# A change to a kernel

A Trainium2 kernel in raw Bass. Each change is traced through the code before it is run; then its result is given, and at the end why.

## The inputs

From the reference program:

~~~python
D_MODEL = 1024
BATCH = 1
SEQ = 2048
DEPTH = 1
GRID_W = 64
CTX_LEN = 256
D_MIX = D_MODEL
D_CONF = D_MIX // 4
D_SC = D_MIX // 4
GLA_HEADS = 4
GLA_DK = D_MIX // 4 // GLA_HEADS
GLA_DV = D_MIX // 2 // GLA_HEADS
GLA_RANK = 16
GLA_TAU = 16.0
GLA_CHUNK = 32
CONF_K = 31
SC_K = 3
N_EXPERTS = 16
EC_FACTOR = 2
D_EXPERT = D_MODEL
EPS = 1e-6
CONF_IN = 2 * D_CONF
GLA_QK = GLA_HEADS * GLA_DK
GLA_V = GLA_HEADS * GLA_DV
SC_IN = 3 * D_SC
OFF_Q = CONF_IN
OFF_K = OFF_Q + GLA_QK
OFF_V = OFF_K + GLA_QK
OFF_AF = OFF_V + GLA_V
OFF_AB = OFF_AF + GLA_RANK
OFF_R = OFF_AB + GLA_RANK
OFF_SC = OFF_R + GLA_V
D_IN = OFF_SC + SC_IN
SPLITS = [OFF_Q, OFF_K, OFF_V, OFF_AF, OFF_AB, OFF_R, OFF_SC]
kernel_name = 'hybrid_conformer_gla_shortconv_ec_moe_dit'
_drawn_inputs = setup_inputs
def setup_inputs(seed: int = 0) -> dict:
    key = jax.random.key(seed)
    ks = jax.random.split(key, 32)
    f32 = jnp.float32
    nrm = lambda k, shape, scale: jax.random.normal(k, shape, f32) * scale
    L = DEPTH
    return {
        'x': nrm(ks[0], (BATCH, SEQ, D_MODEL), 1.0),
        'c': nrm(ks[1], (BATCH, D_MODEL), 1.0),
        'ctx': nrm(ks[2], (BATCH, CTX_LEN, D_MODEL), 1.0),
        'c_ctx': nrm(ks[3], (D_MODEL,), 1.0),
        'ada_w': nrm(ks[4], (L, D_MODEL, 6 * D_MODEL), 0.5 * D_MODEL ** -0.5),
        'ada_b': nrm(ks[5], (L, 6 * D_MODEL), 0.02),
        'norm1_w': 1.0 + nrm(ks[6], (L, D_MODEL), 0.02),
        'norm2_w': 1.0 + nrm(ks[7], (L, D_MODEL), 0.02),
        'w_in': nrm(ks[8], (L, D_MODEL, D_IN), D_MODEL ** -0.5),
        'conf_dw_w': nrm(ks[9], (L, CONF_K, D_CONF), CONF_K ** -0.5),
        'conf_dw_b': nrm(ks[10], (L, D_CONF), 0.02),
        'conf_ln_w': 1.0 + nrm(ks[11], (L, D_CONF), 0.02),
        'conf_ln_b': nrm(ks[12], (L, D_CONF), 0.02),
        'gla_wa_f': nrm(ks[13], (L, GLA_RANK, GLA_QK), GLA_RANK ** -0.5),
        'gla_ba_f': nrm(ks[14], (L, GLA_QK), 0.02),
        'gla_wa_b': nrm(ks[15], (L, GLA_RANK, GLA_QK), GLA_RANK ** -0.5),
        'gla_ba_b': nrm(ks[16], (L, GLA_QK), 0.02),
        'gla_gn_w': 1.0 + nrm(ks[17], (L, GLA_V), 0.02),
        'sc_w': nrm(ks[18], (L, SC_K, D_SC), SC_K ** -0.5),
        'sc_b': nrm(ks[19], (L, D_SC), 0.02),
        'w_out': nrm(ks[20], (L, D_MIX, D_MODEL), D_MIX ** -0.5),
        'router_w': nrm(ks[21], (L, D_MODEL, N_EXPERTS), D_MODEL ** -0.5),
        'exp_w1': nrm(ks[22], (L, N_EXPERTS, D_MODEL, D_EXPERT), D_MODEL ** -0.5),
        'exp_w3': nrm(ks[23], (L, N_EXPERTS, D_MODEL, D_EXPERT), D_MODEL ** -0.5),
        'exp_w2': nrm(ks[24], (L, N_EXPERTS, D_EXPERT, D_MODEL), D_EXPERT ** -0.5),
        'final_norm_w': 1.0 + nrm(ks[25], (D_MODEL,), 0.02),
    }
def setup_inputs(seed=0):
    import zlib
    import numpy as np
    out = dict(_drawn_inputs(seed))
    spreads = {}
    factors = {'ctx': 6.679,
     'c_ctx': 8.0,
     'norm1_w': 6.098,
     'norm2_w': 23.129,
     'conf_dw_b': 64.0,
     'conf_ln_w': 200.0,
     'conf_ln_b': 200.0,
     'gla_wa_f': 3.759,
     'gla_ba_f': 64.0,
     'gla_wa_b': 2.969,
     'gla_ba_b': 64.0,
     'gla_gn_w': 64.0,
     'sc_b': 64.0,
     'final_norm_w': 22.204}
    for name, (base, spread) in spreads.items():
        noise = np.random.default_rng([zlib.crc32(name.encode()), seed]).standard_normal(out[name].shape)
        drawn = base * np.exp(spread * noise) if base else spread * noise
        out[name] = __import__('jax').numpy.asarray(drawn.astype(out[name].dtype))
    for name, factor in factors.items():
        out[name] = (out[name] * factor).astype(out[name].dtype)
    return out
~~~

## The kernel

This version passes the check below. Parts that the changes do not touch are left out, as marked.

~~~python
import math
from contextlib import ExitStack
import concourse.bass as bass
from concourse import mybir
F32 = mybir.dt.float32
F32R = mybir.dt.float32r
BF16 = mybir.dt.bfloat16
F16 = mybir.dt.float16
I32 = mybir.dt.int32
U32 = mybir.dt.uint32
ALU = mybir.AluOpType
ACT = mybir.ActivationFunctionType
AX = mybir.AxisListType
P = 128
D = 1024
KD = D // P
L = 2048
LC = 256
LT = L + LC
NT = L // P
# ... lines 21 to 25 left out
HEADS = 4
DK = 64
DV = 128
# ... lines 29 to 50 left out
    def sb(name, shape, dt=F32):
        return stack.enter_context(nc.sbuf_tensor(name, shape, dt))
# ... lines 53 to 69 left out
def phase_project(nc, v, sem, block, low, top, tail):
# ... lines 71 to 76 left out
    NE_TILES = 3
# ... lines 78 to 85 left out
    tile_at = {col: i for i, (col, _) in enumerate(tiles)}
# ... lines 87 to 96 left out
    slot_of = {u: k % NS for k, u in enumerate(staged)}
    use_of = {u: k // NS for k, u in enumerate(staged)}
# ... lines 99 to 117 left out
        return parts[j][1] > 0
    def lat_before(j):
        return sum(lat(x) for x in range(j))
    LAT_ONLY = ("q1_decay", "k1_decay", "q4_decay", "mid", "kc", "k1", "q1", "q4x", "q4p")
    EXPS = ("abs", "exp", "log", "k3_decay", "fac", "q1_decay", "k1_decay", "q4_decay")
    PRODUCTS = ("a", "sums", "marks", "end", "gsum", "mid", "k3x", "k3p", "kc", "k1", "q1", "q4x", "q4p")
    def steps(names, j):
        return [n for n in names if lat(j) or n not in LAT_ONLY]
    def through(names, j, name):
        return sum(len(steps(names, x)) for x in range(j)) + steps(names, j).index(name) + 1
    def lat_ahead(j):
        return max((x for x in range(j) if lat(x)), default=-1)
    groups = [[2 * g, 2 * g + 1] for g in range(9)]
    NK = len(groups) * KD
    NFIRST, NX, NPIECE = 8, 6, 24
    k_steps = {(u, k): [] for u in range(NEARLY) for k in range(KD)}
    turned_by = []
    for a in range(len(AREAS)):
        for m in range(2 * KD if a + 1 < len(AREAS) else 0):
            at = a * NE_TILES * KD + m * 20 // (2 * KD)
            k_steps[at // KD, at % KD].append(KD + 2 * KD * a + m)
    for u in range(NEARLY):
        turned_by.append((turned_by[-1] if u else KD) + sum(len(k_steps[u, k]) for k in range(KD)))
    F, B = slice(0, DK), slice(DK, P)
    taps = [CONF_K // 2] + [t for t in range(CONF_K) if t != CONF_K // 2]
    g_tiles, a_tiles = ([i for i, (_, kind) in enumerate(tiles) if kind == k] for k in "ga")
    conv_start = [first[a_tiles[0]] + 5, first[a_tiles[1]] + 5]
    conv_stop = [first[g_tiles[1]] + 1, LAST - 3]
    NPAIR = L // P + 2
    NSTEP = L // P
    with ExitStack() as st:
        sb, _ = alloc(nc, st)
        zbuf, acc = sb("zbuf", [P, L]), sb("acc", [P, L])
        zone = nc.sbuf_base
        kd, qd, vt = sb("kd", [P, NB]), sb("qd", [P, NB]), sb("vt", [P, NB])
        ke, bs, dm, q1, kc, q4, kp = (sb(n, [P, NB]) for n in ("ke", "bs", "dm", "q1", "kc", "q4", "kp"))
        ktok, vtok, ust = (sb(n, [P, 4, P]) for n in ("ktok", "vtok", "ust"))
        pt, ost = sb("pt", [P, 4, P]), sb("ost", [P, NB])
        wab, af = sb("wab", [P, 2, P]), sb("af", [P, NB])
        begin, m_up = sb("begin", [P, NB], BF16), sb("m_up", [P, P])
        lnq = sb("lnq", [P, 1])
        mg, gsum = sb("mg", [P, 2, NB // CH]), sb("gsum", [P, NB // P])
# ... lines 160 to 166 stand in the diff
        v.state = [nc.alloc_sbuf_tensor_at(f"state{g}", [P, NPAIR, DV], F32, offset=top + g * NPAIR * DV * 4)
                   for g in range(HEADS)]
        def at(name, shape, offset, dt=F32):
            return nc.alloc_sbuf_tensor_at(name, shape, dt, offset=offset)
        AREA = KD * NB * 4
        adaw = [at(f"adaw{i}", [P, KD, 256], low + int(off * AREA)) for i, off in enumerate((2, 2.5, 6, 6.5, 3, 3.5))]
        mrow, junk = at("mrow", [P, 2, 256], low + 7 * AREA), at("junk", [P, D], low + 7 * AREA + AREA // 2)
        swide, pick2 = at("swide", [P, KD, 32], low + AREA), at("pick2", [P, 2], low + AREA + KD * P)
        wraw2 = at("wraw2", [P, KD, P], low + AREA + 2 * KD * P)
        xb = [at(f"xb{i}", [P, D], zone + i * D * 4) for i in range(NX)]
        hf = [at(f"hf{i}", [P, 2 * P], zone + NX * D * 4 + i * D) for i in range(4)]
        madd = [at("madd", [P, D], zone + NX * D * 4), xb[5]]
        spare = zone + (NX + 1) * D * 4
        wa_hi, wa_lo = (at(f"wa_{n}", [P, KD, 32], spare + i * D, F32R) for i, n in enumerate(("hi", "lo")))
        m16, a16, m8, a8 = (at(n, [16, P], spare + i * P * 4) for i, n in enumerate(("m16", "a16", "m8", "a8")))
        m8, a8 = m8[0:8, :], a8[0:8, :]
        raw_rows = v.aff[:, :, :].rearrange("p t e -> p (t e)")
        crow, vrow = raw_rows[0:2 * KD, 0:P], raw_rows[:, P:2 * P]
        n8, mcol = raw_rows[0:8, 0:P], raw_rows[:, P:P + 24]
# ... lines 186 to 192 stand in the diff
            "w_loaded", "w_hi_ready", "w_lo_ready", "multiplied", "act_read", "gate_ready", "z_ready", "tap_added",
            "conv_stored", "cleared", "filled", "cut", "mask_ready", "wab_loaded0", "wab_loaded1", "a_loaded",
            "k_loaded", "q_loaded", "v_loaded",
            "logits_ready", "head_exps", "head_products", "v_turned",
            "k_turned", "v_read", "k_read", "updated", "u_read", "forward_ready", "u_stored", "q4p_stored", "scores_ready",
            "early_copied", "late_copied", "masked", "outputs_ready", "o_read", "o_stored", "rows_loaded",
            "rows_link", "rows_ready", "rows_stored",
            "c_loaded", "c_turned", "vectors_loaded", "constants_set", "vectors_ready", "silu_exp_ready", "silu_ready",
            "vectors_turned", "ada_multiplied", "ada_read", "mod_turned", "mod_ready", "squares_ready", "roots_ready",
            "wide_ready", "x_log_ready", "x_normal", "x_turned", "h_ready", "h_hi_ready", "h_lo_ready", "dve_link", "piece_added", "pieces_summed",
            "mods_read", "mods_turned")}
        ada_loaded, x_loaded = [sem(f"a_ada{i}") for i in range(6)], [sem(f"a_x{i}") for i in range(NX)]
        stage_stored = [sem(f"b_st{i}") for i in range(NS)]
        state_loaded = [sem(f"b_s{g}") for g in range(HEADS)]
        backward = [sem(f"b_bw{g}") for g in range(HEADS)]
        v.done = {"multiplied": (S["multiplied"], NU), "act_read": (S["act_read"], act_reads(NU - 1)),
                  "z_ready": (S["z_ready"], dve_reads(NU - 1)), "o_stored": (S["o_stored"], 16 * 4 * HEADS),
                  "q4p_stored": (S["q4p_stored"], 16 * 4 * HEADS), "conv_stored": (S["conv_stored"], 32),
                  "rows_stored": (S["rows_stored"], 32), "u_read": (S["u_read"], NJ), "forward_ready": (S["forward_ready"], forward_steps(NJ - 1)),
                  "a_ready": (S["head_products"], through(PRODUCTS, NJ - 1, "a")),
      "k_read": (S["k_read"], NJ), "o_read": (S["o_read"], 4 * HEADS),
                  "logits_ready": (S["logits_ready"], NJ)}
        for r in range(1, 9):
            v.done[f"area{r}"] = (S["multiplied"], LAST + r)
        v.state_loaded, v.backward = [(s, 32) for s in state_loaded], [(s, NSTEP) for s in backward]
        v.stage_done = {r: [(s, 16 * sum(x == i for u, x in slot_of.items() if u < LAST + r))
                            for i, s in enumerate(stage_stored)] for r in range(9)}
        def wait(eng, s, value):
            if value > 0:
                eng.wait_ge(S[s], value)
        def ch3(ap, c=CH):
            return ap.rearrange("p (c t) -> p c t", t=c)
        def wait_stored(eng, i):
            upto = max(last_of[:i + 1])
            for slot in range(NS):
                n = sum(slot_of[u] == slot for u in staged if u <= upto)
                if n:
                    eng.wait_ge(stage_stored[slot], 16 * n)
        def wait_exps(eng, j, name):
            if j >= 0:
                eng.wait_ge(S["head_exps"], through(EXPS, j, name))
        def wait_products(eng, j, name):
# ... lines 235 to 249 left out
        vectors = [
# ... lines 251 to 262 left out
            (vrow[R_AB:R_AB + 16, :], by_row(v.ada_b[0, 0:2 * D])),
# ... lines 264 to 271 left out
        def _(sp):
# ... lines 273 to 278 left out
            def gate_weights(h):
                if h >= 2:
                    sp.wait_ge(S["logits_ready"], 5 * (h - 1))
                for f, (wa, ba) in enumerate(((v.gla_wa_f, v.gla_ba_f), (v.gla_wa_b, v.gla_ba_b))):
# ... lines 283 to 334 left out
            def piece(d):
# ... lines 336 to 340 left out
                sp.dma_start(xb[d % 5][:, :], v.ada_w[0, k * P:(k + 1) * P, (2 + j) * D:(3 + j) * D]
# ... lines 342 to 375 left out
            for tile, src in ((a16[:, :], v.ada_b[0, 2 * D:4 * D]), (a8, v.ada_b[0, 4 * D:5 * D]), (n8, v.norm2_w[0])):
                sp.dma_start(tile, by_row(src)).then_inc(S["rows_loaded"], 16)
            for u in range(NSLOT):
# ... lines 379 to 387 left out
                if u == 23:
                    sp.wait_ge(S["rows_ready"], 2)
                    sp.dma_start(by_row(v.modrows[0:2 * D]), m16[:, :]).then_inc(S["rows_stored"], 16)
                    sp.dma_start(by_row(v.modrows[2 * D:3 * D]), m8).then_inc(S["rows_stored"], 16)
# ... lines 392 to 404 left out
        def _(pool):
            def store(u):
                i, n = units[u]
                _, tok, w = area(n)
                col = tiles[i][0]
                pool.wait_ge(S["act_read"], act_reads(u))
                pool.dma_start(v.uT[col:col + width(i), tok:tok + w], stage[slot_of[u]][0:width(i), 0:w]
# ... lines 412 to 446 left out
        def _(act):
# ... lines 448 to 534 left out
            def square(i):
                act.wait_ge(x_loaded[i % NX], 16 * (i // NX + 1))
                wait(act, "squares_ready", i)
                nc.scalar.activation(junk[:, :], xb[i % NX][:, :], ACT.Square,
                                     accum_out=ssq[:, i:i + 1]).then_inc(S["squares_ready"], 1)
            def root(g):
                c = slice(2 * g, 2 * g + 2)
                act.wait_ge(S["squares_ready"], 2 * g + 2)
                nc.scalar.activation(msq[:, c], ssq[:, c], ACT.Ln, bias=v.epsc[:, :], scale=1.0 / D
                                     ).then_inc(S["x_log_ready"], 1)
                act.wait_ge(S["x_log_ready"], g + 1)
                nc.scalar.activation(rst[:, c], msq[:, c], ACT.Exp, scale=-0.5).then_inc(S["roots_ready"], 1)
            def normal(i):
                act.wait_ge(S["roots_ready"], i // 2 + 1)
                nc.scalar.activation(xb[i % NX][:, :], xb[i % NX][:, :], ACT.Copy, scale=rst[:, i:i + 1]
# ... lines 550 to 828 left out
        def _(pe):
# ... lines 830 to 845 left out
            def turn_rows(n):
# ... lines 847 to 850 left out
                for t, i in enumerate(groups[g]):
# ... lines 852 to 895 left out
            def scores(j):
# ... lines 897 to 902 left out
                for t in range(4):
                    o = slice(t * P, (t + 1) * P)
                    for early, (half, bk) in enumerate(((F, bsf), (B, bsb))):
# ... lines 906 to 908 left out
                for t in range(4):
                    for early, (half, bk) in enumerate(((F, bsf), (B, bsb))):
# ... lines 911 to 971 left out
def tail_stage(nc, v, sem, low, high):
    NBK, TILES = L // NB, NB // P
    HALF = D // 2
# ... lines 975 to 977 left out
    def place(start):
        at = [start]
        def take(name, shape, dt=F32):
            tile = nc.alloc_sbuf_tensor_at(name, shape, dt, offset=at[0])
            at[0] += -(-math.prod(shape[1:]) * 4 // 32) * 32
            return tile
        return take, at
    if True:
        AREA = KD * NB * 4
        def area(n, part):
            return place(low + (4 * part + n) * AREA)[0]
# ... lines 989 to 991 left out
        wo_hi, wo_lo = ([area(1 + i, part)(f"{n}{i}", [P, 4, D], F32R) for i in range(2)]
                        for part, n in enumerate(("wo_hi", "wo_lo")))
        raw = [area(1 + i, 1)(f"wo_raw{i}", [P, 4, D]) for i in range(2)]
# ... lines 995 to 998 left out
        mb, h2t = take("mb", [P, 3, D]), take("h2t", [P, KD, P])
        take, at = place(high + HEADS * (L // P + 2) * DV * 4)
# ... lines 1001 to 1004 left out
        v.rows_at = at[0]
        xt, h2 = [take(f"xt{i}", [P, D]) for i in range(2)], [take(f"h2{i}", [P, D]) for i in range(2)]
        v.short_at = at[0]
# ... lines 1008 to 1010 left out
        ssq, lns, rst = (take("o_" + n, [P, NT]) for n in ("ssq", "lns", "rst"))
        nmax, esum, erec = (take("o_" + n, [P, NT]) for n in ("nmax", "esum", "erec"))
        assert at[0] <= nc.sbuf_usable_end
# ... lines 1014 to 1018 left out
        S = {n: sem("d_" + n) for n in (
            "ones_set", "conv_loaded", "query_loaded0", "query_loaded1", "query_ahead0", "query_ahead1", "gate_loaded0", "gate_loaded1", "short_loaded",
            "w_loaded0", "w_loaded1", "w_hi_ready", "w_lo_ready",
            "mean_ready", "centred", "squares_ready", "squares_summed", "log_ready", "root_ready", "scaled",
            "inter_ready", "added", "gated", "silu_ready", "short_product", "short_link", "short_ready",
            "mods_loaded", "router_loaded", "x_loaded0", "x_loaded1",
# ... lines 1025 to 1100 left out
        def sync_body(sp):
            done(sp, "multiplied", "rows_stored")
            block_in(sp, 1)
            sp.dma_start(mb[:, :, :], v.modrows.rearrange("(j n) -> j n", n=D).partition_broadcast(P)
# ... lines 1105 to 1355 left out
        def scalar_body(act):
# ... lines 1357 to 1365 left out
            def row_root(t):
                c = slice(t, t + 1)
                act.wait_ge(S["x2_ready"], 2 * t + 2)
                nc.scalar.activation(h2[t % 2][:, :], xt[t % 2][:, :], ACT.Square, accum_out=ssq[:, c]
                                     ).then_inc(S["row_squares"], 1)
                act.wait_ge(S["row_squares"], t + 1)
                nc.scalar.activation(lns[:, c], ssq[:, c], ACT.Ln, bias=v.epsc[:, :], scale=1.0 / D
                                     ).then_inc(S["row_log"], 1)
                act.wait_ge(S["row_log"], t + 1)
                nc.scalar.activation(rst[:, c], lns[:, c], ACT.Exp, scale=-0.5).then_inc(S["row_root"], 1)
# ... lines 1376 to 1502 left out
        def vector_body(dve):
# ... lines 1504 to 1522 left out
            def normal(t):
                dve.wait_ge(S["row_root"], t + 1)
                nc.vector.scalar_tensor_tensor(h2[t % 2][:, :], xt[t % 2][:, :], rst[:, t:t + 1], mb[:, 2, :],
# ... lines 1526 to 1571 left out
def route_stage(nc, v, sem, low, high):
# ... lines 1573 to 1579 left out
    def place(start):
        at = [start]
        def take(name, shape, dt=F32, size=4):
            tile = nc.alloc_sbuf_tensor_at(name, shape, dt, offset=at[0])
            at[0] += -(-math.prod(shape[1:]) * size // 32) * 32
            return tile
        return take, at
    if True:
        AREA = KD * NB * 4
        take, at = place(high)
        adaw = [take(f"r_adaw{i}", [P, KD, 256]) for i in range(4)]
        silu_c, bias2 = take("silu_c", [P, KD, P]), take("bias2", [P, D])
        pick, lanes = take("pick", [P, SUB, P], F16, 2), take("lanes", [P, SUB, P], F16, 2)
        apart, apart8 = take("apart", [P, P], I32), take("apart8", [P, P], I32)
        same, same8 = take("same", [P, P], BF16, 2), take("same8", [P, P])
        onesb, before, far = (take(n, [P, P], BF16, 2) for n in ("onesb", "before", "far"))
        begin = take("r_begin", [P, NE, NT], BF16, 2)
        steps16, steps_high = take("steps16", [P, SUB, GE], F16, 2), take("steps_high", [P, SUB, GE], F16, 2)
        token = take("token", [P, NT])
        steps_of, quarter = take("steps_of", [P, ROUNDS + 1, 4], I32), take("quarter", [P, 4], I32)
        row, row8, row16 = take("row", [P, 1], I32), take("row8", [P, 1], I32), take("row16", [P, 1])
        base, cand, inc, step = take("base", [P, 4], I32), take("cand", [P, 4], I32), take("inc", [P, 1]), take("step", [P, 1], I32)
        part_count, got = take("part_count", [P, 3], BF16, 2), take("got", [P, 3])
        assert at[0] <= v.rows_at
        take, at = place(v.short_at)
        afft, over, thr_wide = take("afft", [P, 2 * P]), take("over", [P, 3, 2 * P], BF16, 2), take("thr_wide", [P, P])
        above, eq, cum_above, cum_eq = (take(n, [P, NE, NT], BF16, 2) for n in ("above", "eq", "cum_above", "cum_eq"))
        assert at[0] <= v.short_at + 3 * (NB + 2) * 4
        take, at = place(low + 6 * AREA + 4096 * 1)
        hot_high, hot_low, hot_token = (take(n, [P, 2 * NT, SUB, GE], F16, 2) for n in ("hot_high", "hot_low", "hot_token"))
        slot_above, slot = take("slot_above", [P, NE, NT]), take("slot", [P, NE, NT])
        high16, low16 = take("high16", [P, NT, NE], F16, 2), take("low16", [P, NT, NE], F16, 2)
        found = take("found", [P, 2, SUB, GE], F16, 2)
        assert at[0] <= high
        bgate = [v.bank[5], v.bank[7]]
        bcnt, babove, bthr, beq, btok, bfound = (v.bank[i] for i in (0, 1, 2, 3, 4, 6))
        S = {n: sem("r_" + n) for n in (
            "apart_ready", "row_ready", "quarter_ready", "steps_made", "mask8_ready", "scan_set", "steps_set", "lanes_ready",
            "before_ready", "far_ready", "same_ready",
            "aff_turned", "aff_stored", "silu_ready", "bias_loaded", "parts_counted", "counts_summed", "thr_spread", "thr_turned",
            "masks_ready", "scans_ready", "above_ranked", "ties_ranked", "above_read", "hot_low_ready", "low_weighted",
            "tokens_placed", "hot_high_ready", "blocks_ready", "found_ready", "list_ready", "gate_ready",
            "pick_far", "pick_ready", "dve_link")}
# ... lines 1623 to 1628 stand in the diff
            return bank[:, 0:NT * NE].rearrange("p (e t) -> p e t", t=NT)
        def gate_loads(sp):
            for i in range(4):
                o = 5 * D + i * 256
                sp.dma_start(adaw[i][:, :, :], v.ada_w[0, :, o:o + 256].rearrange("(k p) n -> p k n", p=P)
                             ).then_inc(ada_loaded[i], 16)
            sp.dma_start(bias2[:, :], v.ada_b[0, 5 * D:].partition_broadcast(P)).then_inc(S["bias_loaded"], 16)
        def first_expert(sp):
            for key in RAW_ORDER:
                load_expert(sp, v, 0, key)
        def weights_out(sp):
            sp.dma_start(v.aff_rows.rearrange("(t p) e -> p t e", p=P), v.aff[:, :, :]).then_inc(S["aff_stored"], 16)
        def masks(pool):
            pool.iota(apart[:, :], pattern=[[1, P]], base=P, channel_multiplier=-1).then_inc(S["apart_ready"], 1)
            pool.iota(row[:, :], pattern=[[0, 1]], base=0, channel_multiplier=1).then_inc(S["row_ready"], 1)
            pool.iota(quarter[:, :], pattern=[[1, 4]], base=0, channel_multiplier=0).then_inc(S["quarter_ready"], 1)
            pool.wait_ge(S["quarter_ready"], 1)
            for i in range(ROUNDS):
                pool.tensor_scalar(steps_of[:, i, :], quarter[:, :], float(1 << (28 - 2 * i)), None, ALU.mult
                                   ).then_inc(S["steps_made"], 1)
            pool.memset(steps_of[:, ROUNDS, :], 0).then_inc(S["steps_made"], 1)
            pool.memset(onesb[:, :], 1.0).then_inc(S["scan_set"], 1)
            pool.memset(before[:, :], 1.0).then_inc(S["scan_set"], 1)
            pool.memset(begin[:, :, :], 1.0).then_inc(S["scan_set"], 1)
            pool.wait_ge(S["scan_set"], 3)
            pool.memset(begin[:, :, 0:1], 0.0).then_inc(S["scan_set"], 1)
            pool.affine_select(out=before[:, :], in_=before[:, :], compare_op=ALU.is_gt, fill=0.0, base=0,
                               pattern=[[1, P]], channel_multiplier=-1).then_inc(S["before_ready"], 1)
        def tables(pool):
            pool.iota(steps16[:, :, :], pattern=[[1, SUB], [0, GE]], base=0, channel_multiplier=0,
                      allow_small_or_imprecise_dtypes=True).then_inc(S["steps_set"], 1)
            pool.iota(steps_high[:, :, :], pattern=[[SUB, SUB], [0, GE]], base=int(HALF_WAY) - FAR, channel_multiplier=0,
                      allow_small_or_imprecise_dtypes=True).then_inc(S["steps_set"], 1)
            pool.iota(token[:, :], pattern=[[P, NT]], base=0, channel_multiplier=1,
                      allow_small_or_imprecise_dtypes=True).then_inc(S["steps_set"], 1)
            pool.iota(lanes[:, :, :], pattern=[[-1, SUB], [1, P]], base=0, channel_multiplier=0,
                      allow_small_or_imprecise_dtypes=True).then_inc(S["lanes_ready"], 1)
        def wide_silu(act):
            nc.scalar.activation(silu_c[:, :, :], v.scol[:, :, 0:1].to_broadcast([P, KD, P]), ACT.Copy
                                 ).then_inc(S["silu_ready"], 1)
            nc.scalar.activation(far[:, :], v.ident[:, :], ACT.Copy, scale=float(-FAR)).then_inc(S["far_ready"], 1)
        def same_masks(dve):
# ... lines 1671 to 1693 left out
        def emit(block):
            @block.tensor
            def _(pe):
# ... lines 1697 to 1751 left out
                last.then_inc(S["list_ready"], 1)
# ... lines 1753 to 1770 left out
            def _(dve):
# ... lines 1772 to 1807 left out
                for i, (src, cum) in enumerate(((above, cum_above), (eq, cum_eq))):
# ... lines 1809 to 1832 left out
                dve.wait_ge(S["blocks_ready"], 1)
                nc.vector.tensor_tensor(found[:, :, :, :].rearrange("p g b e -> p g (b e)"),
                                        bfound[:, 0:2 * P].rearrange("p (g c) -> p g c", g=2),
                                        same8[:, :].unsqueeze(1).to_broadcast([P, 2, P]), ALU.mult
                                        ).then_inc(S["found_ready"], 1)
                dve.wait_ge(S["gate_ready"], 1)
                dve.wait_ge(S["bias_loaded"], 16)
                def gate_rows(i):
                    c = slice(i * 512, (i + 1) * 512)
                    return nc.vector.tensor_tensor(v.gate2[:, c], bgate[i][:, :], bias2[:, c], ALU.add)
                gate_rows(0)
                dve.wait_ge(S["list_ready"], 1)
                for s, bank in enumerate((btok, bcnt)):
                    nc.vector.tensor_scalar(v.gidx[s][:, :], bank[:, 0:1], 0.0, None, ALU.add
                                            ).then_inc(v.s_gather_index, 1)
                for s, bank in enumerate((btok, bcnt)):
                    nc.vector.tensor_copy(v.tok[:, :, s], bank[:, 0:NE])
                link(gate_rows(1))
        route = Env()
        route.gate_loads, route.first_expert, route.weights_out, route.masks, route.tables = (
            gate_loads, first_expert, weights_out, masks, tables)
        route.wide_silu, route.same_masks, route.turn_weights, route.gate, route.emit = (
            wide_silu, same_masks, turn_weights, gate, emit)
        return route
RAW_ORDER = [(0, 0), (1, 0), (0, 1), (1, 1), (2, 0), (2, 1)]
def load_expert(sp, v, e, key):
    m, a = key
    one = bass.ds(e, 1)
    if m < 2:
        w = (v.exp_w1, v.exp_w3)[m]
        src = w[0, one, :, a * 512:(a + 1) * 512].rearrange("o (k p) n -> p (o k) n", p=P)
    else:
        src = v.exp_w2[0, one, a * 512:(a + 1) * 512, :].rearrange("o (k p) n -> p (o k) n", p=P)
    sp.dma_start(v.raw[key][:, :, :], src).then_inc(v.s_raw[key], 16)
def phase_experts(nc, v, sem, block, start):
    NI, NR = 24, 4
    FD = KD
    with ExitStack() as st:
        _, ps = alloc(nc, st)
        at = [start]
        def sb(name, shape, dt=F32):
            tile = nc.alloc_sbuf_tensor_at(name, shape, dt, offset=at[0])
# ... lines 1875 to 1887 stand in the diff
        yo = [sb(f"yo{i}", [P, D]) for i in range(2)]
        pause = sb("epause", [P, 2])
# ... lines 1890 to 1896 stand in the diff
        bh = [ps(f"bh{i}", [P, 512]) for i in range(2)]
        bt = [ps(f"ebt{i}", [P, 512]) for i in range(2)]
        by = [ps(f"eby{i}", [P, 512]) for i in range(4)]
        S = {n: sem("e_" + n) for n in (
            "w_hi_ready", "w_lo_ready", "item_multiplied", "silu_ready", "hidden_ready", "hidden_hi_ready",
            "hidden_lo_ready", "turned", "x_hi_ready", "x_lo_ready", "y_ready", "gathered0", "gathered1",
            "scattered0", "scattered1", "scatter_over", "gates_loaded0", "gates_loaded1", "scatter_index_ready",
            "pause_set", "carried", "weight_loaded", "squares_ready", "row_ready", "rows_stored", "sum_ready",
            "row_log_ready", "row_root_ready", "last_summed", "picked_ready", "picked_stored", "ident_ready", "dve_link")}
        S["gather_index_ready"] = v.s_gather_index
        rows_loaded = [sem(f"e_rows{g}") for g in range(5)]
        ROW_GROUPS = ((0, 3), (3, 7), (7, 11), (11, 15), (15, 16))
        last_item = {(0, 0): 6, (1, 0): 7, (0, 1): 14, (1, 1): 15, (2, 0): 19, (2, 1): 23}
        def wait(eng, s, value):
            if not isinstance(value, int) or value > 0:
                eng.wait_ge(s, value)
        def item_slot(n):
            return (n % 2, n // 2 // 4) if n < 16 else (2, (n - 16) // 4)
        def item_src(n):
            t = raw[item_slot(n)]
            return t[:, :, (n // 2 % 4) * P:(n // 2 % 4 + 1) * P] if n < 16 else t[:, (n - 16) % 4, :]
        def item_dst(buf, n):
            ap = buf[n % NR][:, :]
            return ap.rearrange("p (k c) -> p k c", k=KD) if n < 16 else ap
        def group(t):
            return next(g for g, (first, end) in enumerate(ROW_GROUPS) if first <= t < end)
        def rows(t):
            g = group(t)
            if g == 0:
                return spare[t][:, :]
            i = t - ROW_GROUPS[g][0]
            return raw[RAW_ORDER[g - 1]][:, 2 * i:2 * i + 2, :].rearrange("p a b -> p (a b)")
        def loop(eng, body):
            body(0, True, False)
            with eng.Fori(1, NE - 1) as e:
                body(e, False, False)
            body(NE - 1, False, True)
        if True:
            @block.sync
            def _(sp):
                with sp.Fori(1, NE) as e:
                    for key in RAW_ORDER:
# ... lines 1939 to 1942 left out
                for g, (first, end) in enumerate(ROW_GROUPS):
# ... lines 1944 to 2007 left out
            def _(pe):
# ... lines 2009 to 2019 left out
                def down(f, s, half):
                    c, w, n = slice(s * P, (s + 1) * P), slice(half * 512, (half + 1) * 512), 16 + f
                    return mm3(nc, by[2 * s + half][:, :], ht_hi[:, f, c], ht_lo[:, f, c],
                               shi[n % NR][:, w], slo[n % NR][:, w], start=(f == 0), stop=(f == FD - 1))
                def body(e, first, last_e):
                    pe.wait_ge(S["x_lo_ready"], e * 4 + 4)
                    for f in range(FD):
                        wait(pe, S["hidden_ready"], e * FD + (f - 1))
                        for m in range(2):
                            n = 2 * f + m
                            pe.wait_ge(S["w_lo_ready"], e * NI + (n + 1))
                            for k in range(KD):
                                c = slice(k * P, (k + 1) * P)
                                last = mm3(nc, bh[f % 2][:, m * CAP:(m + 1) * CAP], shi[n % NR][:, c], slo[n % NR][:, c],
# ... lines 2034 to 2038 left out
                    for f in range(FD - NR if last_e else FD):
# ... lines 2040 to 2051 left out
                    if last_e:
                        for s in range(2):
                            for f in range(FD - NR, FD):
# ... lines 2055 to 2068 left out
            def _(act):
                def split(e, n):
# ... lines 2071 to 2073 left out
                    wait(act, S["item_multiplied"], e * NI + (n - NR + 1))
                    nc.scalar.activation(item_dst(shi, n), item_src(n), ACT.Copy).then_inc(S["w_hi_ready"], 1)
# ... lines 2076 to 2087 left out
                def squares(first, end):
                    for t in range(first, end):
# ... lines 2090 to 2092 left out
                        nc.scalar.activation(junk[:, :], rows(t), ACT.Square, accum_out=ssq[:, t:t + 1]
                                             ).then_inc(S["squares_ready"], 1)
                def root(first, end):
                    c = slice(first, end)
                    act.wait_ge(S["squares_ready"], end)
                    nc.scalar.activation(msq[:, c], ssq[:, c], ACT.Ln, bias=v.epsc[:, :], scale=1.0 / D
                                         ).then_inc(S["row_log_ready"], 1)
                    n_logs[0] += 1
                    act.wait_ge(S["row_log_ready"], n_logs[0])
                    nc.scalar.activation(rst[:, c], msq[:, c], ACT.Exp, scale=-0.5).then_inc(S["row_root_ready"], 1)
                n_logs = [0]
                def body(e, first, last):
                    for f in range(FD + 1):
                        if not (first and f < NR // 2):
                            split(e, 2 * f)
                            if last and f >= 5:
                                squares(2 * f - 8, 2 * f - 6)
                            split(e, 2 * f + 1)
                        if last and f == 4:
                            squares(0, 2)
                        if f:
                            silu(e, f - 1)
                            hid_hi(e, f - 1)
                    if last:
                        split(e, 18)
                        split(e, 19)
                        nc.scalar.preload_act_table_set("natural_log_exp_and_others")
                        root(4, 10)
                        split(e, 20)
                        squares(10, 11)
                        split(e, 21)
                        squares(11, 12)
                        split(e, 22)
                        squares(12, 13)
                        split(e, 23)
                        squares(13, 16)
                        root(10, 16)
                    else:
                        for j in range(0, 4, 2):
                            tok_hi(e + 1, j)
                            tok_hi(e + 1, j + 1)
                            split(e, 18 + j)
                            split(e, 19 + j)
                        split(e, 22)
                        split(e, 23)
# ... lines 2138 to 2143 stand in the diff
                loop(act, body)
                for s in range(2):
                    act.wait_ge(S["sum_ready"], s + 1)
                    act.wait_ge(S["squares_ready"], NT + s)
                    nc.scalar.activation(junk[:, :], yo[s][:, :], ACT.Square, accum_out=ssq[:, NT + s:NT + s + 1]
                                         ).then_inc(S["squares_ready"], 1)
                    root(NT + s, NT + s + 1)
            @block.vector
            def _(dve):
                link = linker(dve, S["dve_link"])
                def split(e, n):
                    dve.wait_ge(S["w_hi_ready"], e * NI + (n + 1))
                    nc.vector.tensor_tensor(item_dst(slo, n), item_src(n), item_dst(shi, n), ALU.subtract
                                            ).then_inc(S["w_lo_ready"], 1)
                def hid(e, f):
                    dve.wait_ge(S["silu_ready"], e * FD + (f + 1))
                    nc.vector.tensor_tensor(hft[f % 2][:, :], sil[f % 2][:, :], bh[f % 2][:, CAP:2 * CAP], ALU.mult
                                            ).then_inc(S["hidden_ready"], 1)
                def hid_lo(e, f):
                    dve.wait_ge(S["hidden_hi_ready"], e * FD + (f + 1))
                    nc.vector.tensor_tensor(ht_lo[:, f, :], hft[f % 2][:, :], ht_hi[:, f, :], ALU.subtract
                                            ).then_inc(S["hidden_lo_ready"], 1)
                def tok_lo(e, j):
                    s, k0 = j // 2, 4 * (j % 2)
                    dve.wait_ge(S["x_hi_ready"], e * 4 + (j + 1))
                    nc.vector.tensor_tensor(xt_lo[:, k0:k0 + 4, s * P:(s + 1) * P],
                                            bt[j % 2][:, :].rearrange("p (k c) -> p k c", c=P),
                                            xt_hi[:, k0:k0 + 4, s * P:(s + 1) * P], ALU.subtract).then_inc(S["x_lo_ready"], 1)
                def index(dst, e, s, signal):
                    nc.vector.tensor_scalar(dst[s][:, :], v.tok[:, :, s][:, bass.ds(e, 1)], 0.0, None, ALU.add
                                            ).then_inc(signal, 1)
                def roots(first, end):
                    c = slice(first, end)
                    dve.wait_ge(S["squares_ready"], end)
                    link(nc.vector.tensor_scalar(msq[:, c], ssq[:, c], 1.0 / D, EPS, ALU.mult, ALU.add))
                    rsqrt(nc, link, rst[:, c], msq[:, c], nt[:, c])
                def normal(first, end):
                    if first == 0:
                        dve.wait_ge(S["weight_loaded"], 16)
                    for t in range(first, end):
                        if t >= 4:
                            dve.wait_ge(S["row_root_ready"], 1 if t < 10 else 2)
                        nc.vector.scalar_tensor_tensor(rows(t), rows(t), rst[:, t:t + 1], fw[:, :],
# ... lines 2187 to 2199 left out
                def finished(s):
                    dve.wait_ge(S["row_root_ready"], 3 + s)
                    nc.vector.scalar_tensor_tensor(yo[s][:, :], yo[s][:, :], rst[:, NT + s:NT + s + 1], fw[:, :],
# ... lines 2203 to 2212 left out
                def body(e, first, last):
# ... lines 2214 to 2216 left out
                    for f in range(FD + 1):
                        if not (first and f < NR // 2):
# ... lines 2219 to 2245 left out
                        normal(8, 9)
                        split(e, 23)
                        normal(9, 11)
                        picked(0)
                        normal(11, 13)
                        finished(0)
                        normal(13, 16)
                        picked(1)
                        finished(1)
                    else:
                        for j in range(0, 4, 2):
                            tok_lo(e + 1, j)
                            tok_lo(e + 1, j + 1)
                            split(e, 18 + j)
                            split(e, 19 + j)
                        split(e, 22)
                        split(e, 23)
                for n in range(NR):
                    split(0, n)
                for j in range(4):
                    tok_lo(0, j)
                loop(dve, body)
def trunk_kernel(nc, v):
    in_use = []
    v.prep, v.intra, v.upd, v.modrows = (nc.dram_tensor(n, shape, F32, kind="Internal").ap() for n, shape in (
        ("prep", (HEADS, P, L)), ("intra", (HEADS, P, L)), ("upd", (HEADS, P, L // P + 2, DV)), ("modrows", (3 * D,))))
    v.aff_rows = v.accT[0:NE, :].rearrange("a (b e) -> (a b) e", e=NE)
    def sem(name):
        in_use.append(nc.alloc_semaphore(name=name))
        return in_use[-1]
    with ExitStack() as keep:
        sb, ps = alloc(nc, keep)
        v.ident = sb("ident", [P, P])
        v.epsc = sb("epsc", [P, 1])
        v.vcol_at = -(-nc.sbuf_base // 32) * 32
        v.vcol = sb("vcol", [P, P])
        v.scol = sb("scol", [P, KD, 2])
        v.shift1, v.scale1 = sb("shift1", [P, 2, KD]), sb("scale1", [P, 2, KD])
        v.pair_decay = sb("pair_decay", [P, HEADS, L // P + 2])
        v.aff = sb("aff", [P, NT, NE])
        v.tok = sb("tok", [P, NE, 2])
        low = nc.sbuf_base
# ... lines 2288 to 2293 stand in the diff
                with ExitStack() as cst:
                    csb, _ = alloc(nc, cst)
                    v.hc_hi, v.hc_lo = csb("hc_hi", [P, KD, LC], F32R), csb("hc_lo", [P, KD, LC], F32R)
                tail = tail_stage(nc, v, sem, low, high)
                n_tail = len(in_use)
                phase_project(nc, v, sem, block, low, high, tail)
                project = in_use[n_tail:]
                def recycle():
                    nc.clear_and_free_semaphores(project)
                    v.s_raw = {k: sem(f"e_raw{k[0]}{k[1]}") for k in RAW_ORDER}
                    v.s_gather_index = sem("e_gather_index_ready")
                    v.route = route_stage(nc, v, sem, low, high)
                v.recycle = recycle
                v.gate2 = nc.alloc_sbuf_tensor_at("gate2", [P, D], F32, offset=low)
                v.raw = {(m, a): nc.alloc_sbuf_tensor_at(f"raw{m}{a}", [P, KD, 512] if m < 2 else [P, 4, D], F32,
                                                         offset=low + D * 4 + i * KD * 512 * 4)
                         for i, (m, a) in enumerate(RAW_ORDER)}
                v.gidx = [nc.alloc_sbuf_tensor_at(f"gidx{s}", [P, 1], U32, offset=nc.sbuf_usable_end // 32 * 32 - 64 + 32 * s)
                          for s in range(2)]
                tail.emit(block)
                v.route.emit(block)
            phase_experts(nc, v, sem, block, low + D * 4 + len(RAW_ORDER) * KD * 512 * 4)
_INS = ['x', 'c', 'ctx', 'c_ctx', 'ada_w', 'ada_b', 'norm1_w', 'norm2_w', 'w_in', 'conf_dw_w', 'conf_dw_b',
        'conf_ln_w', 'conf_ln_b', 'gla_wa_f', 'gla_ba_f', 'gla_wa_b', 'gla_ba_b', 'gla_gn_w', 'sc_w', 'sc_b',
        'w_out', 'router_w', 'exp_w1', 'exp_w3', 'exp_w2', 'final_norm_w']
_OUTS = [((1, 2048, 1024), 'float32')]
_SCRATCH = {'mods': (2, 5 * D), 'uT': (D_IN, LT), 'accT': (2 * P, L), 'oT': (HEADS * DV, L), 'h2d': (L, D), 'x2d': (L, D)}
def kernel(**inputs):
    import numpy as _np
    import concourse.bacc as _bacc
    from concourse import mybir as _mybir
    from concourse.bass_utils import run_bass_kernel_spmd as _run
    nc = _bacc.Bacc("TRN2", target_bir_lowering=False, num_devices=1)
    arrays, v = {}, Env()
    for name in _INS:
        a = _np.ascontiguousarray(inputs[name])
        arrays[f"in_{name}_dram"] = a
        v.__dict__[name] = nc.dram_tensor(f"in_{name}_dram", a.shape, _mybir.dt.from_np(a.dtype),
                                          kind="ExternalInput").ap()
    for name, shape in _SCRATCH.items():
        v.__dict__[name] = nc.dram_tensor(name, shape, _mybir.dt.float32, kind="Internal").ap()
    for i, (shape, dtype) in enumerate(_OUTS):
# ... lines 2336 to 2341 left out
~~~

## The check

Each version is built for the chip and then run in the instruction-level simulator with its race detector on. The run must end, and the outputs must be finite and agree with the reference within bounds. A version can fail by a data race, a semaphore race, a deadlock, NaN or inf, wrong values, a read of memory that it has not written, or a refusal by the build. The simulator fills memory that was never written with NaN and refuses most reads of bytes that still belong to an earlier tile. The race detector takes semaphore waits and drains, with what follows from them, as order. Queue order serves between TensorE's matmuls and transposes, except in the row-tile case below; on another engine it does not order a compute instruction's write after an earlier compute instruction's read, whatever the distance. It also counts as data races, when nothing orders them, two engines on one PSUM bank and 32-partition quadrant, reads included; two matmuls from different row tiles of one tiling mode into one bank and quadrant; and two Pool instructions in which different Q7 cores both read or both write the same 16 partitions, the cores being counted from each operand's start partition. A wait on an engine's compute instruction covers its earlier compute instructions. Most reads of SBUF or PSUM bytes last written under another tensor's name are refused, padding included.

## Change 1, to the kernel above

~~~diff
--- before.py
+++ after.py
@@ -160,7 +160,7 @@
         fac_k, fac_q = sb("fac_k", [P, NB // P, 2]), sb("fac_q", [P, NB // P, 2])
         one = sb("one", [P, 1])
         wraw = sb("wraw", [P, KD, P])
-        gap = sb("gap", [P, 8])
+        gap = sb("gap", [P, 56])
         whi = [sb(f"whi{i}", [P, KD, P], F32R) for i in range(2)]
         wlo = [sb(f"wlo{i}", [P, KD, P], F32R) for i in range(2)]
         stage = [sb(f"stage{i}", [P, NB]) for i in range(NS)]
@@ -186,7 +186,8 @@
         small = v.pair_decay[:, :, :].rearrange("p h c -> p (h c)")
         st1, st2 = small[:, 0:16], small[:, 16:32]
         modt = small[:, 32:64].rearrange("p (s j) -> p s j", s=2)
-        ssq, msq, rst = (sb(n, [P, 18]) for n in ("ssq", "msq", "rst"))
+        ssq, rst = (sb(n, [P, 18]) for n in ("ssq", "rst"))
+        msq = v.tok[:, :, :].rearrange("p e s -> p (e s)")[:, 0:18]
         bank, (zb, bvk, bu, bsf, bsb) = v.bank[0:NBANK], v.bank[NBANK:8]
         tpb = [zb, bvk, bu, bsf]
         S = {n: sem("b_" + n) for n in (
@@ -1623,6 +1624,7 @@
         ada_loaded = [sem(f"r_ada{i}") for i in range(4)]
         v.aff_stored = S["aff_stored"]
         v.hot_free = (S["blocks_ready"], 1)
+        v.found_free = (S["list_ready"], 1)
         def by_half(ap):
             return ap.rearrange("p t (g e) -> p (t g) e", e=GE)
         def ranked(bank):
@@ -1875,13 +1877,18 @@
             at[0] += -(-math.prod(shape[1:]) * 4 // 32) * 32
             return tile
         raw, raw_loaded = v.raw, v.s_raw
-        shi = [sb(f"shi{i}", [P, D], F32R) for i in range(NR)]
-        slo = [sb(f"slo{i}", [P, D], F32R) for i in range(NR)]
+        def behind(shift):
+            at[0] += (shift - at[0]) % 256
+        shi, slo = [], []
+        for i, shift in enumerate((0, 32, 64, 96)):
+            behind(shift)
+            shi.append(sb(f"shi{i}", [P, D], F32R))
+            slo.append(sb(f"slo{i}", [P, D], F32R))
         xs_words = [sb(f"xs{i}", [P, D], F32R) for i in range(2)]
         xs = [t[:, :].bitcast(F32) for t in xs_words]
-        at[0] += 32
+        behind(96)
         xt_hi, xt_lo = sb("xt_hi", [P, KD, CAP], F32R), sb("xt_lo", [P, KD, CAP], F32R)
-        at[0] += 224
+        behind(0)
         ht_hi, ht_lo = sb("ht_hi", [P, FD, CAP], F32R), sb("ht_lo", [P, FD, CAP], F32R)
         sil = [sb(f"sil{i}", [P, CAP]) for i in range(2)]
         hft = [sb(f"hft{i}", [P, CAP]) for i in range(2)]
@@ -1890,7 +1897,8 @@
         ident_r = nc.alloc_sbuf_tensor_at("ident_r", [P, P], F32R, offset=v.vcol_at)
         gates = [sb(f"gates{i}", [P, NE]) for i in range(2)]
         fw, junk = sb("fw", [P, D]), sb("fjunk", [P, D])
-        ssq, msq, rst, nt = (sb("f_" + n, [P, NT + 2]) for n in ("ssq", "msq", "rst", "nt"))
+        small = sb("f_small", [P, 4 * (NT + 2)])
+        ssq, msq, rst, nt = (small[:, i * (NT + 2):(i + 1) * (NT + 2)] for i in range(4))
         spare = [sb(f"spare{i}", [P, D]) for i in range(3)]
         gidx = v.gidx
         sidx = [sb(f"sidx{i}", [P, 1], U32) for i in range(2)]
@@ -2138,6 +2146,8 @@
                 act.wait_ge(*v.hot_free)
                 nc.scalar.activation(ident_r[:, :], v.ident[:, :], ACT.Copy).then_inc(S["ident_ready"], 1)
                 for n in range(NR):
+                    if n == NR - 1:
+                        act.wait_ge(*v.found_free)
                     split(0, n)
                 for j in range(4):
                     tok_hi(0, j)
@@ -2288,6 +2298,8 @@
         with nc.Block() as block:
             with ExitStack() as hst:
                 hsb, ps = alloc(nc, hst)
+                hsb("h_gap", [P, 16])
+                low = nc.sbuf_base
                 v.h_hi, v.h_lo = hsb("h_hi", [P, L // NB, KD, NB], F32R), hsb("h_lo", [P, L // NB, KD, NB], F32R)
                 high = nc.sbuf_base
                 v.bank = [ps(f"bank{i}", [P, 512]) for i in range(8)]
~~~

### Trace

1. The hunks, in order.
 - `gap` goes from 8 to 56 floats, so `whi`, `wlo`, `stage` and later tiles of `phase_project` move by 192 B.
 - `msq` of `phase_project` leaves its own tile for columns 0:18 of `v.tok` (32 floats).
 - New name `v.found_free = (S["list_ready"], 1)`.
 - `shi` and `slo` become interleaved pairs with `behind(0, 32, 64, 96)`. The fixed pads around `xt_*` and `ht_*` become `behind(96)` and `behind(0)`.
 - Four `f_` tiles become slices of `f_small`.
 - ACT waits on `found_free` before `split(0, 3)`.
 - A 64 B `h_gap` is placed, and `low` is taken again after it.

2. `gap` and space in `phase_project`. The tiles placed at fixed offsets from `zone` sit before `gap`: `spare` is zone + 28672, and `wa_hi`, `wa_lo` end by about zone + 30720, while `wraw` and `gap` come later. `zone` stands after `zbuf` and `acc` only, so these offsets do not change relative to each other. Net growth is 192 − 96 (`msq`) + 64 (`h_gap`) = 160 B.
 In bytes, with 32 B slots and CH = 64: the keep tiles give 2688, `h_gap` 64, the h tiles 131072, so `high` is 133824. From there `zbuf` and `acc` take 16384, `kd` to `m_up` 35328, `lnq`, `mg`, `gsum`, the two `fac`, `one` 224, `wraw` 4096, `gap` 224, `whi` and `wlo` 16384, `ssq` and `rst` 192. That is 206656 before `stage`. NS is in left-out lines; three stages would give 212800 of about 208 KiB, a narrow fit that also depends on the base address. This cannot be decided from the printed lines, but no excess follows from them.

3. `msq` in `v.tok`. Root g writes `msq[:, c]` by ACT Ln, raises `x_log_ready`, waits for g+1, then reads by Exp. For g = 0 the columns are 0:2, for g = 4 they are 8:10, for g = 8 they are 16:18; all lie below 32 and inside one tensor name. The rearrange `p e s -> p (e s)` is contiguous. Can the later owner collide? `nc.vector.tensor_copy(v.tok[:, :, s], ...)` for s = 0, 1 runs after `list_ready`. The Exp feeds `roots_ready`, then `x_normal`, the turned h, the projection and everything that leads to the list, so the write is ordered after the read. Both copies together rewrite all 32 columns before `index` reads any. Closed; whether a left-out line uses `v.tok` in between cannot be seen.

4. `h_gap` and `low`. `low` equals the base just before `h_hi`, as before, so `area(n, part)` still meets `h_hi` (4 areas) and `h_lo` (4 areas). `high` moves by the same 64 B. Route's asserts compare places that all move together. The tail assert against `sbuf_usable_end` loses 64 B; its total is not printed. `h_gap` itself is never read.

5. Where do the expert tiles fall on route's tiles? `place(low + 6 * AREA + 4096 * 1)` is low + 102400, and the experts start at low + 4096 + 6·16384 = low + 102400: the same byte. From the shapes, with SUB·GE = 128 (`same8` spreads over `(b e)`), the route tiles relative to this start are `hot_high` 0–8192, `hot_low` 8192–16384, `hot_token` 16384–24576, `slot_above` and `slot` to 26624, `high16` and `low16` to 27648, `found` 27648–28160. The end of h is 28672.
 Before, all four `shi` came first (0–16384), and all `slo` after.
 Now, with p0 the first pad: `shi0` p0, `slo0` p0+4096, `shi1` p0+8224, `slo1` p0+12320, `shi2` p0+16448 to p0+20544, `slo2` to p0+24640, `shi3` p0+24672 to p0+28768, `slo3` to p0+32864. So ACT now writes over `hot_token` (by `shi2`) and over slots, `high16`, `low16` and `found` (by `shi3`).

6. Is `shi3` safe? `found` is written by DVE after `blocks_ready` and then read by PE, so `hot_free` alone would not do. The added `if n == NR - 1: act.wait_ge(*v.found_free)` stands before `split(0, 3)`. `last.then_inc(S["list_ready"], 1)` is on PE after it used `found`, and DVE itself takes `list_ready` at 1 as leave to read the result banks. The DVE reads of slots precede `found_ready`, which PE needs. The writes are ordered.

7. Is `shi2` safe with only `blocks_ready`? It covers `hot_token`. The PE lines are left out. DVE, after `blocks_ready`, builds `found` from the finished `bfound` bank, and what follows on PE turns `found` into the list. `blocks_ready` comes after `tokens_placed` and `hot_high_ready` in the name list, and the hot tables serve to fill `bfound`. If the block matmuls are the last readers of `hot_token`, the wait covers them, earlier PE instructions included. Nothing printed shows a later reader, though nothing printed excludes one.

8. The DVE writes. `split(0, n)` on DVE waits `w_hi_ready`, and comes after DVE's `wait_ge(S["list_ready"], 1)`. So `slo0` to `slo3` are ordered after the PE reads of hot tables and `found`. `slo3` reaches into `r_adaw0` and `r_adaw1`; `adaw` is spent in the gate, and `gate_ready` was waited on.

9. Deadlock by the new wait? ACT holds at `split(0, 3)`; the list needs PE and DVE's `found`. DVE's chain up to `list_ready` waits on `blocks_ready`, `gate_ready`, `bias_loaded`, none of which needs an expert split. ACT's route work is issued earlier than the expert body. The count is 1 from one increment, never cleared in the printed lines. Closed.

10. The remaining expert layout. After `slo3` and `xs`, the address is 96 mod 256, so `behind(96)` adds 0; after `xt_*`, `behind(0)` adds 160. The pads total p0 + 256, against 256 before. `f_small` takes 288 against 384.
 End: `shi`/`slo` 32768, `xs` 8192, pads 256, `xt` and `ht` 32768, `sil`/`hft` 4096, `yo` 8192, `pause` 32, `gates` 128, `fw`/`junk` 8192, `f_small` 288, `spare` 12288, `sidx` 64 make 107264. The start is 105152, with p0 = 64 for a zero base: the end is 212480, under `gidx` at 212928. A small base still fits, since p0 shrinks as the base grows to 64.
 Do shifted tiles meet a live reader? `bias2` (start + 65536) is read by `gate_rows(1)` after the list. The `ht_*` tiles lie there, but are written only after PE used tokens split by DVE later in its queue, and `link(gate_rows(1))` follows with a wait. Closed.

11. `f_small` slices are F32, starting at 72 B steps, aligned to 4 B as the Trainium skill's SBUF page asks. `ssq[:, t:t+1]` and `msq[:, c]` name the same relative columns; each is written before it is read by the same calls as before.

12. Weighing. The riskiest new access is `shi3` over `found`, closed by `act.wait_ge(*v.found_free)`; next is `shi2` over `hot_token`, which rests on `hot_free` and unseen PE lines. Space in `phase_project` is narrow but not shown to break. If a fault remains, a data race on `hot_token` or a build refusal is the likeliest. The forecast is a pass.

Verdict before the run: it passes the check (chance of passing: 84 in 100).

### Result

The version passed the check. It also gave the right result on a Trainium2 chip.

## Why change 1 passed

A near version failed with a data race:

~~~text
RaceCondition: Single-core race (core 0)
WRITE(shi3_11249) without proper synchronization with prior op WRITE(found_8113) which is DVE instruction #1156, but this WRITE is only synchronized with DVE instructions through #1155.
Prior Instruction I-11232 : DVE TensorTensor wait:S[r_blocks_ready]>=1 out=[dt.float16@found_8113_set:[[256, 128], [1, 256]]] in=[dt.float32@bank6_set:[[512, 128], [1, 256]], dt.float32@same8_8080_set:[[128, 128], [0, 2], [1, 128]]] op=AluOpType.mult  update:S[r_found_ready]++1
[cut]
~~~

From that version to this one:

~~~diff
--- before.py
+++ after.py
@@ -1625,4 +1625,5 @@
         v.aff_stored = S["aff_stored"]
         v.hot_free = (S["blocks_ready"], 1)
+        v.found_free = (S["list_ready"], 1)
         def by_half(ap):
             return ap.rearrange("p t (g e) -> p (t g) e", e=GE)
@@ -1897,5 +1898,6 @@
         gates = [sb(f"gates{i}", [P, NE]) for i in range(2)]
         fw, junk = sb("fw", [P, D]), sb("fjunk", [P, D])
-        ssq, msq, rst, nt = (sb("f_" + n, [P, NT + 2]) for n in ("ssq", "msq", "rst", "nt"))
+        small = sb("f_small", [P, 4 * (NT + 2)])
+        ssq, msq, rst, nt = (small[:, i * (NT + 2):(i + 1) * (NT + 2)] for i in range(4))
         spare = [sb(f"spare{i}", [P, D]) for i in range(3)]
         gidx = v.gidx
@@ -2145,4 +2147,6 @@
                 nc.scalar.activation(ident_r[:, :], v.ident[:, :], ACT.Copy).then_inc(S["ident_ready"], 1)
                 for n in range(NR):
+                    if n == NR - 1:
+                        act.wait_ge(*v.found_free)
                     split(0, n)
                 for j in range(4):
~~~

The easiest break is ACT's `split(0, 3)`. With `SUB * GE` = 128, which the message's 256-element `found` confirms, `found` lies 27648 to 28160 bytes past the experts' start. The new interleaving puts `shi3` at p0 + 24672 to p0 + 28768 (p0 is `behind(0)`'s pad, below 256), over `found`. Before the change all four `shi` lay within 0 to 16384; the tile over `found` was `slo2`, written by DVE after its own `list_ready` wait.

`hot_free` is (`blocks_ready`, 1). DVE waits for that same value before it writes `found`, so for ACT the wait leaves that write open. The near version had only this wait, and its message says so: WRITE(`shi3_11249`) is synchronized with DVE only through #1155, while I-11232, DVE #1156, writes `found_8113` after `S[r_blocks_ready]>=1`.

`act.wait_ge(*v.found_free)` at `n == NR - 1` waits for `list_ready`, raised by PE on `last`. The PE lines that consume `found` are not printed; the clean run shows the chain covers the DVE write. The deciding rule comes from the stated check and the message: the race detector takes waits and drains, with what follows from them, as order between engines, and without that wait ACT's order on DVE ends at #1155. The `f_small` hunk has no part: without it the end would be 96 bytes higher, 212576 against `gidx` at 212928 for a zero base. The near version on a chip: not run.

The trace in hindsight. Step 6 decided it: `shi3` over `found`, closed by the new wait. A false detail, in step 8: "`slo3` reaches into `r_adaw0` and `r_adaw1`". With the trace's p0 = 64, `slo3` spans 28832 to 32928, and `r_adaw0` alone spans 28672 to 36864, so `r_adaw1` is untouched. `shi3` also enters `r_adaw0`, by 160 bytes, which no step takes up; its order against the gate matmuls is in left-out PE lines.

Steps 2, 3, 6 and 7 rested partly on left-out lines. The result settles, for the simulator, that the build has space, that `v.tok` lends its columns safely, and that `blocks_ready` suffices for `shi2` over `hot_token`. The chip run gave the right result too.

To carry over. When tiles laid over an earlier stage's tiles are reordered, recompute which old tile each writer now covers, and check that its wait comes after that tile's last writer and reader; a semaphore that also starts the old tile's write does not order it.
